# A change to a kernel

A Trainium2 kernel in raw Bass for eight cores. Each change is traced through the code before it is run; then its result is given, and at the end why.

## The inputs

From the reference program:

~~~python
D_MODEL = 1024
BATCH = 16
SEQ = 4096
DEPTH = 1
DEC_BATCH = 32
DEC_SEQ = 64
PAST_LEN = 4096
CHUNK = 64
D_MIX = D_MODEL
D_A = D_MIX // 2
D_B = D_MIX - D_A
D_IN = 2 * D_A + 3 * D_B
CONV_A_WIDTH = 31
CONV_B_WIDTH = 3
D_FF = -(-8 * D_MODEL // (3 * 256)) * 256
EPS = 1e-6
kernel_name = "hybrid_conformer_shortconv_stream_step"
def setup_inputs(seed: int = 0) -> dict:
    key = jax.random.key(seed)
    ks = jax.random.split(key, 20)
    n = jax.random.normal
    f32 = jnp.float32
    return {
        "x_prompt": n(ks[0], (BATCH, SEQ, D_MODEL), f32),
        "x_sample": n(ks[1], (DEC_BATCH, DEC_SEQ, D_MODEL), f32),
        "cache_conv_a": 0.5 * n(ks[2], (DEPTH, DEC_BATCH, CONV_A_WIDTH - 1, D_A), f32),
        "cache_conv_b": 0.5 * n(ks[3], (DEPTH, DEC_BATCH, CONV_B_WIDTH - 1, D_B), f32),
        "norm_mix_pre": 1.0 + 0.01 * n(ks[4], (DEPTH, D_MODEL), f32),
        "norm_mix_post": 1.0 + 0.01 * n(ks[5], (DEPTH, D_MODEL), f32),
        "w_in": n(ks[6], (DEPTH, D_MODEL, D_IN), f32) * D_MODEL ** -0.5,
        "conv_a_w": n(ks[7], (DEPTH, CONV_A_WIDTH, D_A), f32) * CONV_A_WIDTH ** -0.5,
        "conv_a_b": 0.01 * n(ks[8], (DEPTH, D_A), f32),
        "conv_a_ln_g": 1.0 + 0.01 * n(ks[9], (DEPTH, D_A), f32),
        "conv_a_ln_b": 0.01 * n(ks[10], (DEPTH, D_A), f32),
        "conv_b_w": n(ks[11], (DEPTH, CONV_B_WIDTH, D_B), f32) * CONV_B_WIDTH ** -0.5,
        "w_out": n(ks[12], (DEPTH, D_MIX, D_MODEL), f32) * D_MIX ** -0.5,
        "norm_ffn_pre": 1.0 + 0.01 * n(ks[13], (DEPTH, D_MODEL), f32),
        "norm_ffn_post": 1.0 + 0.01 * n(ks[14], (DEPTH, D_MODEL), f32),
        "w_gate_up": n(ks[15], (DEPTH, D_MODEL, 2 * D_FF), f32) * D_MODEL ** -0.5,
        "w_down": n(ks[16], (DEPTH, D_FF, D_MODEL), f32) * D_FF ** -0.5,
    }
~~~

## The kernel

This version passes the check below. Parts that the changes do not touch are left out, as marked.

~~~python
import numpy as np
import concourse.bass as bass
import concourse.mybir as mybir
from concourse.bass_utils import run_bass_kernel_spmd
F32 = mybir.dt.float32
BF16 = mybir.dt.bfloat16
AF = mybir.ActivationFunctionType
ALU = mybir.AluOpType
D = 1024
DA = 512
DB = 512
DIN = 2560
DFF = 2816
KA = 31
KB = 3
EPS = 1e-6
NDC = 8
NFC = 22
NPAR = 37
RING = 8
NTMP = 9
N_CORES = 8
E_ORDER = [0, 4, 1, 5, 2, 6, 3, 7, 12, 16, 8, 13, 17, 9, 14, 18, 10, 15, 19, 11]
class _Op:
    __slots__ = ("eng", "fn", "deps", "idx", "signal", "dma_slot", "dma_val", "waits", "sigval")
class Prog:
    ENGS = ("pe", "act", "dve", "pool", "sp")
    def __init__(self):
        self.ops = {e: [] for e in self.ENGS}
        self.lastw = {}
        self.readers = {}
        self.dma_cnt = {}
    def op(self, eng, fn, reads=(), writes=(), dma_slot=None):
        o = _Op()
        o.eng = eng
        o.fn = fn
        o.idx = len(self.ops[eng])
        o.signal = False
        deps = []
        for r in reads:
            w = self.lastw.get(r)
            if w is not None:
                deps.append(w)
        for r in writes:
            w = self.lastw.get(r)
            if w is not None:
                deps.append(w)
            deps.extend(self.readers.get(r, ()))
        o.deps = deps
        if dma_slot is not None:
            c = self.dma_cnt.get(dma_slot, 0) + 1
            self.dma_cnt[dma_slot] = c
            o.dma_slot = dma_slot
            o.dma_val = 16 * c
            tok = ("dma", dma_slot, 16 * c)
        else:
            o.dma_slot = None
            o.dma_val = 0
            tok = ("eng", eng, o.idx)
        for r in reads:
            self.readers.setdefault(r, []).append(tok)
        for r in writes:
            self.lastw[r] = tok
            self.readers[r] = []
        self.ops[eng].append(o)
        return o
    def finalize(self):
        for e in self.ENGS:
            seen = {}
            for o in self.ops[e]:
# ... lines 71 to 89 left out
                for de, di in need_eng.items():
                    seen[de] = di
                    waits.append(("eng", de, di))
                    self.ops[de][di].signal = True
                for slot, val in need_dma.items():
                    seen[("dma", slot)] = val
                    waits.append(("dma", slot, val))
                o.waits = waits
        for e in self.ENGS:
# ... lines 99 to 103 left out
    def emit_engine(self, e, eng, esem, dsem):
        for o in self.ops[e]:
            for w in o.waits:
                if w[0] == "eng":
                    eng.wait_ge(esem[w[1]], self.ops[w[1]][w[2]].sigval)
                else:
                    eng.wait_ge(dsem[w[1]], w[2])
            ins = o.fn(eng)
            if o.dma_slot is not None:
                ins.then_inc(dsem[o.dma_slot], 16)
            elif o.signal:
                ins.then_inc(esem[e], 1)
class _Psum:
    def __init__(self):
        self.held = [False] * 8
        self.stamp = [0] * 8
        self.clock = 0
    def alloc1(self):
        free = [b for b in range(8) if not self.held[b]]
        assert free, "out of PSUM banks"
        b = min(free, key=lambda k: self.stamp[k])
        self.held[b] = True
        return b
    def alloc_pair(self):
        free = [b for b in range(0, 8, 2) if not self.held[b] and not self.held[b + 1]]
        assert free, "out of PSUM bank pairs"
        b = min(free, key=lambda k: max(self.stamp[k], self.stamp[k + 1]))
        self.held[b] = self.held[b + 1] = True
        return b
    def release(self, *banks):
        for b in banks:
            assert self.held[b]
            self.held[b] = False
            self.clock += 1
            self.stamp[b] = self.clock
def build_program(NP, SEQ, NS, LS=64):
    assert SEQ % 512 == 0 and (NS * LS) % 128 == 0 and NS * (KA - 1) <= 128
    nc = bass.Bass("TRN2", target_bir_lowering=False)
    P = Prog()
    PS = _Psum()
    def din(name, shape, dt=F32):
        return nc.dram_tensor(name, list(shape), dt, kind="ExternalInput").ap()
    def dout(name, shape, dt=F32):
        return nc.dram_tensor(name, list(shape), dt, kind="ExternalOutput").ap()
# ... lines 148 to 171 left out
    ws_in = nc.dram_tensor("ws_in", [10, 128, 2048], BF16, kind="Internal").ap()
    ws_gu = nc.dram_tensor("ws_gu", [NFC, 128, 2048], BF16, kind="Internal").ap()
    ws_dn = nc.dram_tensor("ws_dn", [12, 128, 2048], BF16, kind="Internal").ap()
    from contextlib import ExitStack
    es = ExitStack()
    def sb(name, shape, dt=F32):
        return es.enter_context(nc.sbuf_tensor(name, list(shape), dt))
# ... lines 179 to 184 left out
    gb_t = [sb(f"gb{i}", [128, D]) for i in range(2)]
# ... lines 186 to 193 left out
    cv_ext = sb("cv_ext", [128, 4, 516])
# ... lines 195 to 203 left out
    ps = es.enter_context(nc.psum_tensor("ps", [128, 4096], F32))
    def bank(b, n=512):
        return ps[:, b * 512:b * 512 + n]
    cnt = {"tmp": 0, "st": 0, "st4": 0}
    tmp_pinned = set()
    def new_tmp(pin=False):
        while True:
            i = cnt["tmp"] % NTMP
            cnt["tmp"] += 1
            if i not in tmp_pinned:
                break
        if pin:
            tmp_pinned.add(i)
        return tmp_t[i], ("tmp", i)
    def new_st():
        i = cnt["st"] % 64
        cnt["st"] += 1
        return st[:, i:i + 1], ("st", i)
    def new_st4():
        i = cnt["st4"] % 16
        cnt["st4"] += 1
        return st4[:, 4 * i:4 * i + 4], ("st4", i)
# ... lines 226 to 244 left out
    ST_IN = [("act", 0), ("act", 1), ("h", 0), ("h", 1)]
    ncnv = {"in": 0, "gu": 0}
    late_stores = []
    LATE = [3]
    pending = []
    gpool = {"ap": [("act", 0), ("act", 1)], "pos": 0, "split": ["act"]}
    def set_pool(ap, split=None):
        gpool["ap"] = ap
        gpool["pos"] = 0
        gpool["split"] = split if split is not None else (["act", "act", "act", "pool"] if len(ap) == 4 else ["act"])
    def pool_of(kind, b):
        x = [("x", 2 * b.buf), ("x", 2 * b.buf + 1)]
        return {"pre": [("act", 0), ("act", 1)], "mid": x + [("act", 0)], "D": x + [("xnT", 0), ("xn", 0)]}[kind]
    stored = set()
    def cast_stage(rs):
        for item in list(pending):
            if rs is None or any(r in rs for r in item[0]):
                pending.remove(item)
                item[1]()
    def convert(kind, idx, slot, keep, pos):
# ... lines 265 to 273 left out
        src = w_in_v if kind == "in" else w_gu_v
# ... lines 275 to 288 left out
        def store():
            P.op("sp", lambda e: e.dma_start(out=ws[idx], in_=dst[:, :]),
                 reads=[dst_r] + outs, writes=[w], dma_slot=("wst", slot))
        def cast():
# ... lines 293 to 304 left out
            if keep:
                late_stores.append((slot, store))
                stored.add((kind, idx))
        if kind == "in" and idx < 4:
            cast()
        else:
            pending.append((srs, cast, slot, pos))
        return outs
    def free_slot(slot):
        while any(v[0] == slot for v in late_stores):
            late_stores.pop(0)[1]()
    def flush_stores():
        while late_stores:
            late_stores.pop(0)[1]()
    class Ring:
        def __init__(self, seq):
            self.seq = seq
            self.pos = 0
            self.used = 0
            self.next = 0
            self.extra = {}
            self.turn = {}
        def emit(self):
# ... lines 328 to 330 left out
            slot = n % RING
            if kind != "dn" and (kind, idx) not in stored:
                turn = self.turn.get(kind, {}).get(idx, 0)
                if kind == "gu":
                    self.turn.setdefault(kind, {})[idx] = turn + 1
                self.extra[n] = convert(kind, idx, slot, kind == "in" or turn >= (idx // 2 + 1) % 2, n)
            else:
                if kind != "gu":
                    flush_stores()
                free_slot(slot)
                src = {"in": ws_in, "gu": ws_gu, "dn": ws_dn}[kind][idx]
                cols = 1024 if kind == "dn" and idx % 6 == 5 else 2048
                parts = [("ringp", slot, dc) for dc in range(NDC)]
                P.op("sp", lambda e: e.dma_start(out=ring[slot][:, 0:cols], in_=src[:, 0:cols]),
                     reads=[("ws", kind, idx)], writes=[("ring", slot)] + parts, dma_slot=("ring", slot))
                self.extra[n] = parts
        def fill(self):
            while self.pos < min(self.used + RING, len(self.seq), self.limit):
                self.emit()
                if self.lag is not None:
                    for item in list(pending):
                        if item[3] <= self.pos - 1 - self.lag:
                            pending.remove(item)
                            item[1]()
        limit = 0
        lag = None
        def get(self, kind, idx):
            n = self.next
            assert self.seq[n] == (kind, idx), (self.seq[n], kind, idx)
            self.next += 1
            assert self.pos > n
            slot = n % RING
            for item in list(pending):
                if item[2] == slot:
                    pending.remove(item)
                    item[1]()
            return ring[slot], [("ring", slot)] + self.extra[n]
        def done(self, k):
            self.used += k
            self.fill()
    IN_COLS = [0, 512, 256, 768, 1536, 2048, 1024, 1792, 2304, 1280]
    P.op("sp", lambda e: e.dma_start(out=ident_f[:], in_=ident_in[:, :]), writes=["ident_f"], dma_slot="c0")
    pstage, pstage_r = new_tmp()
    P.op("sp", lambda e: e.dma_start(out=pstage[0:KA, :], in_=conv_a_w[:, :]), writes=[pstage_r], dma_slot="c2")
    P.op("sp", lambda e: e.dma_start(out=pstage[31:32, :], in_=conv_a_b[:, :]), writes=["ps1"], dma_slot="c3")
    P.op("sp", lambda e: e.dma_start(out=pstage[32:33, :], in_=ln_g[:, :]), writes=["ps2"], dma_slot="c4")
    P.op("sp", lambda e: e.dma_start(out=pstage[33:34, :], in_=ln_b[:, :]), writes=["ps3"], dma_slot="c5")
    P.op("sp", lambda e: e.dma_start(out=pstage[34:37, :], in_=conv_b_w[:, :]), writes=["ps4"], dma_slot="c6")
    gstage, gstage_r = new_tmp()
    for k, g in enumerate((g_pre1, g_pre2)):
        P.op("sp", lambda e, k=k, g=g: e.dma_start(out=gstage[k * NDC:(k + 1) * NDC, 0:128],
# ... lines 382 to 387 left out
    def load_gb():
        for i, g in enumerate((g_post1, g_post2)):
            P.op("act", lambda e, i=i, g=g: e.dma_start(out=gb_t[i][:], in_=g[0, :].partition_broadcast(128)),
                 writes=[("gb", i)], dma_slot=("c1", i))
    tb = PS.alloc1()
    def _ptr(e):
        ins = None
        for c in range(4):
            ins = e.transpose(out=bank(tb)[:, c * 64:c * 64 + NPAR], in_=pstage[0:NPAR, c * 128:(c + 1) * 128],
                              identity=ident_f[0:NPAR, 0:NPAR])
        ins = e.transpose(out=bank(tb)[:, 256:272], in_=gstage[0:16, 0:128], identity=ident_f[0:16, 0:16])
        return ins
    P.op("pe", _ptr, reads=[pstage_r, "ps1", "ps2", "ps3", "ps4", "ident_f", gstage_r, ("gs", 0), ("gs", 1)], writes=[("ps", tb)])
    P.op("dve", lambda e: e.tensor_copy(out=gT[:], in_=bank(tb)[:, 256:272]), reads=[("ps", tb)], writes=["gT"])
    P.op("dve", lambda e: e.tensor_copy(out=pT[:], in_=bank(tb)[:, 0:256].rearrange("p (c k) -> p c k", k=64)[:, 0:4, 0:NPAR]),
         reads=[("ps", tb)], writes=["pT"])
    P.op("dve", lambda e: e.tensor_scalar(out=pT[:, :, 0:KA], in0=pT[:, :, 0:KA], scalar1=0.5, scalar2=None, op0=ALU.mult),
         reads=["pT"], writes=["pT"])
    PS.release(tb)
    def prep_out(after):
        for q in range(2):
            P.op("pool", lambda e, q=q: e.dma_start(out=wo_sb[:, 4 * q:4 * q + 4, :], in_=w_out_v[:, 4 * q:4 * q + 4, :]),
                 reads=after, writes=[("wo", q)], dma_slot=("prep_out", q))
    def prep_dn(after):
        for half in range(2):
            for q in range(6):
                nfc = 4 if q < 5 else 2
                P.op("pool", lambda e, half=half, q=q, nfc=nfc: e.dma_start(
                    out=ws_dn_v[half * 6 + q, :, 0:nfc, :], in_=w_dn_v[:, 4 * q:4 * q + nfc, half * 512:(half + 1) * 512]),
                    reads=after, writes=[("ws", "dn", half * 6 + q)], dma_slot=("prep_dn", half * 6 + q))
    def rstd(ss, ss_r, n=1, en="pool"):
        r, r_r = new_st4()
        if en == "act":
# ... lines 421 to 423 left out
            return r, r_r
        t, t_r = new_st4()
        P.op("pool", lambda e: e.tensor_scalar(out=t[:, 0:n], in0=ss[:, 0:n], scalar1=EPS, scalar2=None, op0=ALU.add),
             reads=[ss_r], writes=[t_r])
        P.op("pool", lambda e: e.tensor_tensor(out=r[:, 0:n], in0=t[:, 0:n], in1=neghalf[:, 0:1].broadcast_to([128, n]), op=ALU.pow),
             reads=[t_r, "neghalf"], writes=[r_r])
        return r, r_r
    def norm_tr(xn, xn_r, dstT, dst_name, tt):
        b = PS.alloc1()
        pb = bank(b).bitcast(BF16)
        def _tr(e):
            ins = None
            for c in range(NDC):
                ins = e.transpose(out=pb[:, c * 128:(c + 1) * 128], in_=xn[:, c * 128:(c + 1) * 128], identity=ident_b[:])
            return ins
        P.op("pe", _tr, reads=[xn_r, "ident_b"], writes=[("ps", b)])
        P.op("act", lambda e: e.activation(out=dstT[:, :, tt * 128:(tt + 1) * 128],
                                           in_=pb.rearrange("p (c t) -> p c t", t=128), func=AF.Copy),
             reads=[("ps", b)], writes=[(dst_name, tt)])
        PS.release(b)
    def dma_tr(xn, xn_r, dstT, dst_name, tt):
        P.op("sp", lambda e: e.dma_start_transpose(out=dstT[:, :, tt * 128:(tt + 1) * 128], in_=xn),
             reads=[xn_r], writes=[(dst_name, tt)], dma_slot=("tr", dst_name, tt))
    class Blk:
        pass
    def make_blocks():
        blks = []
        for s in range(NP):
            nb = SEQ // 512
            for k in range(nb):
                b = Blk()
                b.kind = "p"
                b.nseg, b.L, b.TT = 1, 512, 4
                b.first, b.last = (k == 0), (k == nb - 1)
                b.seqs = [s]
                b.xrows = [x_p[s, k * 512 + t * 128:k * 512 + (t + 1) * 128, :] for t in range(4)]
                b.yrows = [y_p[s, k * 512 + t * 128:k * 512 + (t + 1) * 128, :] for t in range(4)]
                blks.append(b)
        xs = x_s.rearrange("s t d -> (s t) d")
        ys = y_s.rearrange("s t d -> (s t) d")
        spb = 512 // LS
        for k0 in range(0, NS, spb):
# ... lines 466 to 469 left out
            b.TT = b.nseg * LS // 128
            b.first, b.last = True, True
            b.seqs = list(range(k0, k0 + b.nseg))
            b.xrows = [xs[k0 * LS + t * 128:k0 * LS + (t + 1) * 128, :] for t in range(b.TT)]
            b.yrows = [ys[k0 * LS + t * 128:k0 * LS + (t + 1) * 128, :] for t in range(b.TT)]
            blks.append(b)
        for i, b in enumerate(blks):
            b.bi = i
# ... lines 478 to 485 left out
        return blks
    blocks = make_blocks()
    nblk = len(blocks)
    def aview(buf, c, b, lo, n, hist):
        w = hist + b.L
        v = buf[:, c, 0:b.nseg * w].rearrange("p (s l) -> p s l", s=b.nseg)
        return v[:, :, lo:lo + n]
    def nview(ap2d, b):
        return ap2d.rearrange("p (s l) -> p s l", s=b.nseg)
    def load_x(b, q="act"):
        for tt in range(b.TT):
            P.op(q, lambda e, tt=tt: e.dma_start(out=x_t[b.buf][:, tt, :], in_=b.xrows[tt]),
                 writes=[("x", b.buf, tt)], dma_slot=("x", q, b.buf, tt))
    def phase_hist(b):
        if not b.first:
            return
        if b.kind == "p":
            for c in range(4):
                P.op("pool", lambda e, c=c: e.memset(aview(a_ext, c, b, 0, KA - 1, KA - 1), 0.0), writes=[("ahist", c)])
                P.op("pool", lambda e, c=c: e.memset(aview(cv_ext, c, b, 0, KB - 1, KB - 1), 0.0), writes=[("bhist", c)])
            return
        s0, ns = b.seqs[0], b.nseg
        for (cache, K1, buf, hname) in ((cache_a, KA - 1, a_ext, "ahist"), (cache_b, KB - 1, cv_ext, "bhist")):
            stg, stg_r = b.cst[hname]
            rows = ns * K1
            tb1 = PS.alloc1()
            def _tr(e, stg=stg, rows=rows, tb1=tb1):
                ins = None
                for c in range(4):
                    ins = e.transpose(out=bank(tb1)[:, c * 128:c * 128 + rows], in_=stg[0:rows, c * 128:(c + 1) * 128],
                                      identity=ident_f[0:rows, 0:rows])
                return ins
# ... lines 518 to 520 left out
            for c in range(4):
                P.op("dve", lambda e, c=c, tb1=tb1, rows=rows, K1=K1, buf=buf, gain=gain: e.tensor_scalar(
                    out=aview(buf, c, b, 0, K1, K1),
                    in0=bank(tb1)[:, c * 128:c * 128 + rows].rearrange("p (s k) -> p s k", k=K1),
                    scalar1=gain, scalar2=None, op0=ALU.mult),
                    reads=[("ps", tb1)], writes=[(hname, c)])
            PS.release(tb1)
    def load_cache(b):
        if b.kind == "p":
            return
        s0, ns = b.seqs[0], b.nseg
        b.cst = {}
        for (cache, K1, hname) in ((cache_a, KA - 1, "ahist"), (cache_b, KB - 1, "bhist")):
            stg, stg_r = new_tmp(pin=True)
            b.cst[hname] = (stg, stg_r)
            P.op("act", lambda e, stg=stg, cache=cache, rows=ns * K1: e.dma_start(
                out=stg[0:rows, :], in_=cache[s0:s0 + ns].rearrange("s t c -> (s t) c")),
                writes=[stg_r], dma_slot=("cst", hname, b.bi))
    def phase0_sq(b):
        ss4, ss4_r = new_st4()
        for tt in range(b.TT):
            P.op("act", lambda e, tt=tt: e.activation(out=xn_t[tt], in_=x_t[b.buf][:, tt, :], func=AF.Square,
                                                      scale=1.0 / 32.0, accum_out=ss4[:, tt:tt + 1]),
                 reads=[("x", b.buf, tt)], writes=[ss4_r, ("xn", tt)])
        b.r4 = rstd(ss4, ss4_r, b.TT)
    def phase0_scale(b):
        r4, r4_r = b.r4
        for tt in range(b.TT):
            P.op("act", lambda e, tt=tt: e.activation(out=xn_t[tt], in_=x_t[b.buf][:, tt, :], func=AF.Copy,
                                                      scale=r4[:, tt:tt + 1]),
                 reads=[("x", b.buf, tt), r4_r], writes=[("xn", tt)])
    def phase0_tr(b):
        for tt in range(b.TT):
            if b.bi >= 2:
                dma_tr(xn_t[tt], ("xn", tt), b.xT, b.xTr, tt)
                continue
            norm_tr(xn_t[tt], ("xn", tt), b.xT, b.xTr, tt)
    def win_mm(b, piece, q):
        N = b.TT * 128
        bk = PS.alloc1()
        slot, srs = piece
        wv = slot.rearrange("p (dc e) -> p dc e", dc=NDC)
        def _mm(e):
            ins = None
            for dc in range(NDC):
                ins = e.matmul(out=bank(bk, N), lhsT=wv[:, dc, q * 128:(q + 1) * 128], rhs=b.xT[:, dc, 0:N],
                               start=(dc == 0), stop=(dc == NDC - 1))
            return ins
        P.op("pe", _mm, reads=srs + [(b.xTr, t) for t in range(b.TT)], writes=[("ps", bk)])
        return bk
    def p1_chunk(b, c, pv, pg, aux=None):
        N = b.TT * 128
        bv = win_mm(b, pv, c % 2)
        bg = win_mm(b, pg, c % 2)
        sg, sg_r = new_tmp()
        P.op("act", lambda e: e.activation(out=sg[:, 0:N], in_=bank(bg, N), func=AF.Tanh, scale=0.5),
             reads=[("ps", bg)], writes=[sg_r])
        if aux is None:
            dst, dst_r = aview(a_ext, c, b, KA - 1, b.L, KA - 1), [("abody", c)]
        else:
            dst, dst_r = aux[c]
        P.op("dve", lambda e: e.scalar_tensor_tensor(
            out=dst, in0=nview(sg[:, 0:N], b), scalar=1.0, in1=nview(bank(bv, N), b), op0=ALU.add, op1=ALU.mult),
            reads=[("ps", bv), sg_r], writes=dst_r)
        PS.release(bv, bg)
    def phaseA1p1(b):
        for c in range(4):
            if c % 2 == 0:
                pv, pg = W.get("in", c), W.get("in", c + 1)
            p1_chunk(b, c, pv, pg)
            if c % 2 == 1:
                W.done(2)
            yield
    def p2_get(g):
        return W.get("in", 4 + 3 * g), W.get("in", 5 + 3 * g), W.get("in", 6 + 3 * g)
    def p2_chunk(b, c, pieces, mid=None):
        N = b.TT * 128
# ... lines 598 to 600 left out
        bgc = win_mm(b, pc, q)
        if mid is not None:
            mid(c)
        bgb = win_mm(b, pg, q)
        vs, vs_r = new_tmp()
        P.op("act", lambda e: e.activation(out=vs[:, 0:N], in_=bank(bvv, N), func=AF.Copy),
             reads=[("ps", bvv)], writes=[vs_r])
        P.op("dve", lambda e: e.tensor_tensor(
            out=aview(cv_ext, c, b, KB - 1, b.L, KB - 1), in0=nview(bank(bgc, N), b), in1=nview(vs[:, 0:N], b), op=ALU.mult),
            reads=[("ps", bgc), vs_r], writes=[("bbody", c)])
        u, u_r = new_tmp()
        P.op("dve", lambda e: e.tensor_scalar(
            out=nview(u[:, 0:N], b), in0=aview(cv_ext, c, b, 0, b.L, KB - 1), scalar1=pT[:, c, 34:35], scalar2=None, op0=ALU.mult),
            reads=[("bbody", c), ("bhist", c), "pT"], writes=[u_r])
        for k in range(1, KB):
            P.op("dve", lambda e, k=k: e.scalar_tensor_tensor(
                out=nview(u[:, 0:N], b), in0=aview(cv_ext, c, b, k, b.L, KB - 1), scalar=pT[:, c, 34 + k:35 + k],
                in1=nview(u[:, 0:N], b), op0=ALU.mult, op1=ALU.add),
                reads=[("bbody", c), ("bhist", c), "pT", u_r], writes=[u_r])
        mh, mh_r = b.mh[c]
        P.op("dve", lambda e: e.tensor_tensor(out=mh[:, 0:N], in0=bank(bgb, N), in1=u[:, 0:N], op=ALU.mult),
             reads=[("ps", bgb), u_r], writes=[mh_r])
        PS.release(bgc, bvv, bgb)
    def phaseA1p2(b, mid=None):
        for c in range(4):
            if c % 2 == 0:
                pieces = p2_get(c // 2)
            p2_chunk(b, c, pieces, mid)
            if c % 2 == 1:
                W.done(3)
            yield
    def phase_conv(b, skew=3, pe=None, addkey=None):
        N = b.TT * 128
        acv = [nview(ac_t[:, c, 0:N], b) for c in range(4)]
        pe = pe or {}
        def first(c):
            P.op("act", lambda e: e.activation(out=acv[c], in_=aview(a_ext, c, b, 0, b.L, KA - 1), func=AF.Identity,
                                               scale=pT[:, c, 0:1], bias=pT[:, c, 31:32]),
                 reads=[("abody", c), ("ahist", c), "pT"], writes=[("ac", c)])
        def rest():
            order = [(k + skew * c - (len(pe[c][1]) if c == 0 and c in pe else 0), c, k) for c in range(4) for k in range(1 + (len(pe[c][1]) if c in pe else 0), KA)]
            order += [(addkey[c], c, None) for c in pe]
            for _, c, k in sorted(order, key=lambda v: v[0]):
                if k is None:
                    bk = pe[c][0]
                    P.op("dve", lambda e, c=c, bk=bk: e.tensor_tensor(out=ac_t[:, c, 0:N], in0=bank(bk, N), in1=ac_t[:, c, 0:N], op=ALU.add),
                         reads=[("ps", bk), ("ac", c)], writes=[("ac", c)])
                    PS.release(bk)
                else:
                    P.op("dve", lambda e, c=c, k=k: e.scalar_tensor_tensor(
                        out=acv[c], in0=aview(a_ext, c, b, k, b.L, KA - 1), scalar=pT[:, c, k:k + 1], in1=acv[c],
                        op0=ALU.mult, op1=ALU.add),
                        reads=[("abody", c), ("ahist", c), "pT", ("ac", c)], writes=[("ac", c)])
                yield
        return first, rest()
    def phase_tail(b, which, cs=range(4), en="pool"):
        buf, K1, body, hist = (a_ext, KA - 1, "abody", "ahist") if which == "a" else (cv_ext, KB - 1, "bbody", "bhist")
        if b.last:
            if which == "a":
                dst = na_p if b.kind == "p" else na_s
            else:
                dst = nb_p if b.kind == "p" else nb_s
            for si, s in enumerate(b.seqs):
                tb1 = PS.alloc1()
                def _t1(e, si=si, tb1=tb1):
                    ins = None
                    for c in range(4):
                        ins = e.transpose(out=bank(tb1)[0:K1, c * 128:(c + 1) * 128],
                                          in_=aview(buf, c, b, b.L, K1, K1)[:, si, :], identity=ident_f[:])
                    return ins
                P.op("pe", _t1, reads=[(body, c) for c in range(4)] + [(hist, c) for c in range(4)] + ["ident_f"],
                     writes=[("ps", tb1)])
                og, og_r = new_tmp()
                osc = 0.5 if which == "a" else 1.0
                P.op("act", lambda e, tb1=tb1, og=og, osc=osc: e.activation(out=og[0:K1, :], in_=bank(tb1)[0:K1, :], func=AF.Copy, scale=osc),
                     reads=[("ps", tb1)], writes=[og_r])
                PS.release(tb1)
                P.op("act", lambda e, s=s, og=og: e.dma_start(out=dst[s, :, :], in_=og[0:K1, :]),
                     reads=[og_r], writes=[("out", which, b.kind, s)], dma_slot=("o" + which, si))
        else:
            for c in cs:
                P.op(en, lambda e, c=c: e.tensor_copy(out=buf[:, c, 0:K1], in_=buf[:, c, b.L:b.L + K1]),
                     reads=[(body, c), (hist, c)], writes=[(hist, c)])
    def phase_ln(b):
        N = b.TT * 128
        def tadd(o, o_r, x, x_r, y, y_r):
            P.op("dve", lambda e: e.tensor_tensor(out=o, in0=x, in1=y, op=ALU.add), reads=[x_r, y_r], writes=[o_r])
        sqs = []
        for c in range(4):
            sq, sq_r = new_tmp(pin=True)
            P.op("act", lambda e, c=c, sq=sq: e.activation(out=sq[:, 0:N], in_=ac_t[:, c, 0:N], func=AF.Square),
                 reads=[("ac", c)], writes=[sq_r])
            sqs.append((sq[:, 0:N], sq_r))
        s0, s0_r = new_tmp(pin=True)
        s1, s1_r = new_tmp()
        tadd(s0[:, 0:N], s0_r, ac_t[:, 0, 0:N], ("ac", 0), ac_t[:, 1, 0:N], ("ac", 1))
        tadd(s1[:, 0:N], s1_r, ac_t[:, 2, 0:N], ("ac", 2), ac_t[:, 3, 0:N], ("ac", 3))
# ... lines 698 to 701 left out
        yield
        bm = PS.alloc_pair()
        be = bm + 1
        P.op("pe", lambda e: e.matmul(out=bank(bm, N), lhsT=ones_f[:], rhs=s0[:, 0:N], start=True, stop=True),
             reads=[s0_r, "ones_f"], writes=[("ps", bm)])
        P.op("pe", lambda e: e.matmul(out=bank(be, N), lhsT=ones_f[:], rhs=sqs[0][0], start=True, stop=True),
             reads=[sqs[0][1], "ones_f"], writes=[("ps", be)])
        for _, r in sqs:
            tmp_pinned.discard(r[1])
        tmp_pinned.discard(s0_r[1])
        msq, msq_r = new_tmp()
        P.op("act", lambda e: e.activation(out=msq[:, 0:N], in_=bank(bm, N), func=AF.Square), reads=[("ps", bm)], writes=[msq_r])
        rs, rs_r = new_tmp(pin=True)
        P.op("dve", lambda e: e.tensor_tensor(out=rs[:, 0:N], in0=bank(be, N), in1=msq[:, 0:N], op=ALU.subtract),
             reads=[("ps", be), msq_r], writes=[rs_r])
        PS.release(be)
        P.op("act", lambda e: e.activation(out=rs[:, 0:N], in_=rs[:, 0:N], func=AF.Ln, bias=eps_t[:, 0:1]),
             reads=[rs_r, "eps_t"], writes=[rs_r])
        P.op("act", lambda e: e.activation(out=rs[:, 0:N], in_=rs[:, 0:N], func=AF.Exp, scale=-0.5), reads=[rs_r], writes=[rs_r])
        yield
        for c in range(4):
            z, z_r = new_tmp()
            P.op("dve", lambda e, c=c, z=z: e.tensor_tensor(out=z[:, 0:N], in0=ac_t[:, c, 0:N], in1=bank(bm, N), op=ALU.subtract),
                 reads=[("ac", c), ("ps", bm)], writes=[z_r])
            P.op("dve", lambda e, z=z: e.tensor_tensor(out=z[:, 0:N], in0=z[:, 0:N], in1=rs[:, 0:N], op=ALU.mult),
                 reads=[z_r, rs_r], writes=[z_r])
            P.op("act", lambda e, c=c, z=z: e.activation(out=mixT[:, c, 0:N], in_=z[:, 0:N], func=AF.Silu,
                                                        scale=pT[:, c, 32:33], bias=pT[:, c, 33:34]),
                 reads=[z_r, "pT"], writes=[("mixT", c)])
            if c == 3:
                PS.release(bm)
                tmp_pinned.discard(rs_r[1])
            if c % 2 == 1:
                yield
    def hres(b, tt):
        return (b.hr, tt) if b.hr == "h" else b.hr + (tt,)
    yq = []
    def put_y():
        while yq:
            b, u = yq.pop(0)
            P.op("sp", lambda e, b=b, u=u: e.dma_start(out=b.yrows[u], in_=b.h[:, u, :]),
                 reads=[hres(b, u)], writes=[("out", "y", b.bi, u)], dma_slot=("y", u))
    def phaseB(b, en="pool"):
        T = {}
        def sa(tt):
            pb = PS.alloc_pair()
            def _mm(e):
                ins = None
                for half in range(2):
                    for cc in range(NDC):
                        m = mixT[:, cc, tt * 128:(tt + 1) * 128] if cc < 4 else b.mh[cc - 4][0][:, tt * 128:(tt + 1) * 128]
                        ins = e.matmul(out=bank(pb + half), lhsT=m, rhs=wo_sb[:, cc, half * 512:(half + 1) * 512],
                                       start=(cc == 0), stop=(cc == NDC - 1))
                return ins
# ... lines 756 to 762 left out
        def sb_(tt):
            pb, r, r_r = T[tt]
            P.op("dve", lambda e: e.scalar_tensor_tensor(
                out=b.h[:, tt, :], in0=bank(pb, 1024), scalar=r[:, 0:1], in1=gb_t[0][:], op0=ALU.mult, op1=ALU.mult),
                reads=[("ps", pb), ("ps", pb + 1), r_r, ("gb", 0)], writes=[hres(b, tt)])
            PS.release(pb, pb + 1)
            P.op("dve", lambda e: e.tensor_tensor(out=b.h[:, tt, :], in0=b.h[:, tt, :], in1=x_t[b.buf][:, tt, :], op=ALU.add),
                 reads=[hres(b, tt), ("x", b.buf, tt)], writes=[hres(b, tt)])
        def sc(tt):
            ss2, ss2_r = new_st()
            P.op("act", lambda e: e.activation(out=xn_t[tt], in_=b.h[:, tt, :], func=AF.Square,
                                               scale=1.0 / 32.0, accum_out=ss2),
                 reads=[hres(b, tt)], writes=[ss2_r, ("xn", tt)])
            T[tt] = rstd(ss2, ss2_r, 1, en)
        def sd(tt):
            r2, r2_r = T[tt]
            P.op("act", lambda e: e.activation(out=xn_t[tt], in_=b.h[:, tt, :], func=AF.Copy, scale=r2[:, 0:1]),
                 reads=[hres(b, tt), r2_r], writes=[("xn", tt)])
        if b.TT == 4:
            order = [(sa, 0), (sa, 1), (sb_, 0), (sa, 2), (sc, 0), (sb_, 1), (sc, 1), (sa, 3), (sb_, 2), (sd, 0),
# ... lines 783 to 786 left out
        for f, tt in order[:cut]:
            f(tt)
        return [lambda f=f, tt=tt: f(tt) for f, tt in order[cut:]]
    def hn_tr(b, tt):
        if tt < b.TT and b.bi >= 1:
            dma_tr(xn_t[tt], ("xn", tt), hnT, "hnT", tt)
        elif tt < b.TT:
            norm_tr(xn_t[tt], ("xn", tt), hnT, "hnT", tt)
    def phaseD(b):
        N = b.TT * 128
        for j in range(NFC):
            q = j % 2
            if q == 0:
                pg, pu = W.get("gu", j), W.get("gu", j + 1)
            pb = PS.alloc_pair()
            def _mm(e, pg=pg, pu=pu, pb=pb, q=q):
                ins = None
                for gu, pc in enumerate((pg, pu)):
                    wv = pc[0].rearrange("p (dc e) -> p dc e", dc=NDC)
                    for dc in range(NDC):
                        ins = e.matmul(out=bank(pb + gu, N), lhsT=wv[:, dc, q * 128:(q + 1) * 128], rhs=hnT[:, dc, 0:N],
                                       start=(dc == 0), stop=(dc == NDC - 1))
                return ins
            P.op("pe", _mm, reads=pg[1] + pu[1] + [("hnT", t) for t in range(b.TT)], writes=[("ps", pb), ("ps", pb + 1)])
            sg, sg_r = new_tmp()
            P.op("act", lambda e, pb=pb, sg=sg: e.activation(out=sg[:, 0:N], in_=bank(pb, N), func=AF.Silu),
                 reads=[("ps", pb)], writes=[sg_r])
            P.op("dve", lambda e, pb=pb, sg=sg, j=j: e.tensor_tensor(out=actT[:, j, 0:N], in0=bank(pb + 1, N), in1=sg[:, 0:N], op=ALU.mult),
                 reads=[("ps", pb + 1), sg_r], writes=[("actT", j)])
            PS.release(pb, pb + 1)
            if q == 1:
                W.done(2)
            yield
    def phaseE_half(b, half):
        banks = []
        for _ in range((b.TT + 1) // 2):
            p_ = PS.alloc_pair()
            banks += [p_, p_ + 1]
        for extra in banks[b.TT:]:
            PS.release(extra)
        banks = banks[:b.TT]
        for q in range(6):
            nfc = 4 if q < 5 else 2
            slot, srs = W.get("dn", half * 6 + q)
            sl = slot.rearrange("p (fc d) -> p fc d", fc=4)
            def _mm(e, q=q, nfc=nfc, sl=sl):
                ins = None
                for f in range(nfc):
                    fc = 4 * q + f
                    for tt in range(b.TT):
                        ins = e.matmul(out=bank(banks[tt]), lhsT=actT[:, fc, tt * 128:(tt + 1) * 128], rhs=sl[:, f, :],
                                       start=(fc == 0), stop=(fc == NFC - 1))
                return ins
            P.op("pe", _mm, reads=srs + [("actT", 4 * q + f) for f in range(nfc)],
                 writes=[("ps", bk) for bk in banks])
            W.done(1)
            yield
        ss, ss_r = new_st4()
        for tt in range(b.TT):
            jk, jk_r = new_tmp()
            P.op("act", lambda e, tt=tt, jk=jk: e.activation(out=jk[:], in_=bank(banks[tt]), func=AF.Square,
                                                            scale=1.0 / 32.0, accum_out=ss[:, tt:tt + 1]),
                 reads=[("ps", banks[tt])], writes=[ss_r, jk_r])
            if half == 0:
                P.op("act", lambda e, tt=tt: e.activation(out=cv_ext[:, tt, 2:514], in_=bank(banks[tt]), func=AF.Copy),
                     reads=[("ps", banks[tt]), ss_r], writes=[("bbody", tt)])
        if half == 0:
            b.ss0 = (ss, ss_r)
            PS.release(*banks)
        else:
            b.ebanks = banks
            s0, s0_r = b.ss0
            P.op("pool", lambda e: e.tensor_tensor(out=ss[:, 0:b.TT], in0=ss[:, 0:b.TT], in1=s0[:, 0:b.TT], op=ALU.add),
                 reads=[ss_r, s0_r], writes=[ss_r])
            b.er4 = rstd(ss, ss_r, b.TT)
    def phaseE_epi(b, allfirst=False):
        banks = b.ebanks
        r4, r4_r = b.er4
        ts = {}
        def stt(tt, half):
            t, t_r = new_tmp()
            r = r4[:, tt:tt + 1]
            if half == 0:
                P.op("dve", lambda e: e.scalar_tensor_tensor(
                    out=t[:], in0=cv_ext[:, tt, 2:514], scalar=r, in1=gb_t[1][:, 0:512], op0=ALU.mult, op1=ALU.mult),
                    reads=[("bbody", tt), r4_r, ("gb", 1)], writes=[t_r])
            else:
                P.op("dve", lambda e: e.scalar_tensor_tensor(
                    out=t[:], in0=bank(banks[tt]), scalar=r, in1=gb_t[1][:, 512:1024], op0=ALU.mult, op1=ALU.mult),
                    reads=[("ps", banks[tt]), r4_r, ("gb", 1)], writes=[t_r])
                PS.release(banks[tt])
            ts[tt, half] = (t, t_r)
        def add(tt, half):
            t, t_r = ts[tt, half]
            P.op("dve", lambda e: e.tensor_tensor(
                out=b.h[:, tt, half * 512:(half + 1) * 512], in0=b.h[:, tt, half * 512:(half + 1) * 512], in1=t[:], op=ALU.add),
                reads=[hres(b, tt), t_r], writes=[hres(b, tt)])
        if allfirst:
            for u in range(b.TT):
                stt(u, 1)
                tmp_pinned.add(ts[u, 1][1][1])
            yield
        for tt in range(0, b.TT, 2):
            if not allfirst:
                for u in (tt, tt + 1):
                    stt(u, 1)
                yield
            else:
                for u in (tt, tt + 1):
                    tmp_pinned.discard(ts[u, 1][1][1])
            for u in (tt, tt + 1):
                stt(u, 0)
                add(u, 1)
                add(u, 0)
                yq.append((b, u))
            if allfirst:
                put_y()
            yield
    def step(g, n=1):
        for _ in range(n):
            next(g, None)
    def drain(g):
        for _ in g:
            pass
    seq = [("in", k) for k in range(10)]
    for i in range(nblk):
        seq += [("gu", k) for k in range(NFC)] + [("dn", k) for k in range(12)]
        if i + 2 < nblk:
            seq += [("in", k) for k in range(10)]
    W = Ring(seq)
    none = iter(())
    NLATE = 2
    def run(fs):
        for f in fs:
            f()
    PET = {0: list(range(1, 9)), 3: list(range(1, 21))}
    def diag(c, k):
        n = k - 1
        if c == 0:
            return (mixT[:, 0:4, :].rearrange("p j t -> p (j t)").bitcast(F32)[:, n * 128:(n + 1) * 128],
                    [("mixT", n // 2), ("dg", c, k)])
        if n < 12:
            ap = actT[:, 16:22, :].rearrange("p j t -> p (j t)").bitcast(F32)
            return ap[:, n * 128:(n + 1) * 128], [("actT", 16 + n // 2), ("dg", c, k)]
        return gb_t[0][:, (n - 12) * 128:(n - 11) * 128], [("gb", 0), ("dg", c, k)]
    def build_diags():
        for c in PET:
            for k in PET[c]:
                ap, rs = diag(c, k)
                P.op("dve", lambda e, ap=ap, c=c, k=k: e.tensor_scalar(out=ap, in0=ident_f[:], scalar1=pT[:, c, k:k + 1], scalar2=None, op0=ALU.mult),
                     reads=["ident_f", "pT"], writes=[rs[1]])
    def pe_conv(bk, c, ks):
        def _mm(e):
            ins = None
            for k in ks:
                ins = e.matmul(out=bank(bk), lhsT=diag(c, k)[0], rhs=a_ext[:, c, k:k + 512],
                               start=(k == PET[c][0]), stop=(k == PET[c][-1]))
            return ins
        rs = [r for k in ks for r in diag(c, k)[1]]
        P.op("pe", _mm, reads=rs + [("abody", c), ("ahist", c)], writes=[("ps", bk)])
    def startup():
        b0, b1 = blocks[0], blocks[1]
        LATE[0] = 9
        load_x(b0, "sp")
# ... lines 951 to 962 left out
        flush_stores()
        pbk = {0: PS.alloc1(), 3: PS.alloc1()}
        first, conv = phase_conv(b0, 5, {c: (pbk[c], PET[c]) for c in PET}, {0: 18.5, 3: 99})
        P1 = [W.get("in", k) for k in range(4)]
        for c in range(4):
            p1_chunk(b0, c, P1[c // 2 * 2], P1[c // 2 * 2 + 1])
            first(c)
            step(conv, (4, 5, 7, 0)[c])
            if c == 2:
                phase0_sq(b1)
# ... lines 973 to 979 left out
        pe_conv(pbk[3], 3, PET[3][:10])
        step(conv, 31)
        aux = []
        for c in range(4):
            ap = h_t[:, c // 2, (c % 2) * 512:(c % 2) * 512 + 512]
            aux.append((nview(ap, b1), [("h", c // 2), ("hx", c)] if c % 2 == 0 else [("hx", c)]))
        for c in range(4):
            p1_chunk(b1, c, P1[c // 2 * 2], P1[c // 2 * 2 + 1], aux)
            step(conv, 4)
        prep_out([("actT", 8)])
        cast_stage(None)
# ... lines 991 to 994 left out
        for c in range(2):
            p2_chunk(b0, c, P2)
            phase_tail(b0, "b", [c], "dve")
            step(conv, 2)
        cast_stage(None)
        gpool["split"] = ["pool"]
        P2b = p2_get(1)
        for c in range(2, 4):
            p2_chunk(b0, c, P2b)
            phase_tail(b0, "b", [c], "dve")
            step(conv, 2)
        pe_conv(pbk[3], 3, PET[3][10:])
        load_gb()
# ... lines 1008 to 1010 left out
        flush_stores()
        drain(conv)
        phase_tail(b0, "a", range(4), "dve")
        ln = phase_ln(b0)
        step(ln, 2)
        for c in range(4):
            dst = aview(a_ext, c, b1, KA - 1, b1.L, KA - 1)
            P.op("dve", lambda e, dst=dst, c=c: e.tensor_copy(out=dst, in_=aux[c][0]),
                 reads=[("h", c // 2), ("hx", c)], writes=[("abody", c)])
        drain(ln)
        for c in range(2):
            p2_chunk(b1, c, P2)
        cast_stage(None)
        first, b1.conv = phase_conv(b1)
        for c in range(4):
            first(c)
        btail = phaseB(b0, "act")
        p2_chunk(b1, 2, P2b)
        run(btail)
        step(b1.conv, 3)
        p2_chunk(b1, 3, P2b)
        step(b1.conv, 3)
        LATE[0] = 3
        set_pool(pool_of("D", b0))
        W.done(3)
        W.lag = 3
        for tt in range(b0.TT):
            hn_tr(b0, tt)
        phase_tail(b1, "b")
    def driver():
        startup()
        epi = none
        for i in range(nblk):
            cur = blocks[i]
            b = blocks[i + 1] if i + 1 < nblk else None
            nb = blocks[i + 2] if i + 2 < nblk else None
            conv = b.conv if b is not None else none
            ln = none
            early = b is not None and nb is None
            late = i < NLATE
            if i < NLATE:
                cast_stage([("actT", j) for j in range(NFC)])
            if nb is not None and not late:
                load_x(nb)
            for j, _ in enumerate(phaseD(cur)):
                if b is not None and b.last and j == 3:
                    phase_tail(b, "b")
                if b is None:
                    step(epi)
                step(conv, 8 if early else ((2 if j < 8 else 4) if i == 0 else 4))
                if early and j >= 16:
                    if j == 16:
                        drain(conv)
                        phase_tail(b, "a")
                        ln = phase_ln(b)
                    step(ln)
                if nb is not None and late and j == 17:
                    cast_stage(None)
                    flush_stores()
                    load_x(nb, "sp")
                if nb is not None and j == (20 if late else 7):
                    phase0_sq(nb)
                if nb is not None and not late and j == 13:
                    phase0_scale(nb)
                if nb is not None and not late and j == 15:
                    phase0_tr(nb)
            set_pool(pool_of("pre", cur))
            for j, _ in enumerate(phaseE_half(cur, 0)):
                step(conv, 7 if i == 0 else 4)
                if nb is not None and late and j == 0:
                    phase0_scale(nb)
                if nb is not None and late and j == 3:
                    phase0_tr(nb)
            drain(conv)
            if b is not None and not early:
                if not b.last:
                    phase_tail(b, "a")
                ln = phase_ln(b)
            if early:
                drain(ln)
                run(phaseB(b))
            for j, _ in enumerate(phaseE_half(cur, 1)):
                if j >= 1:
                    step(ln)
                if early and j >= 3 and j - 3 < b.TT:
                    hn_tr(b, j - 3)
                if b is not None and not early and b.last and j == 3:
                    phase_tail(b, "a")
                if nb is not None and j == 3:
                    load_cache(nb)
            drain(ln)
            epi = phaseE_epi(cur, nb is None)
            if nb is None:
                step(epi)
                if b is None:
                    drain(epi)
                    put_y()
                continue
            for _ in phaseA1p1(nb):
                step(epi)
                step(ln)
            drain(epi)
            drain(ln)
            phase_hist(nb)
            first, nb.conv = phase_conv(nb)
            for c in range(4):
                first(c)
            put_y()
            btail = phaseB(b)
            set_pool(pool_of("mid", b))
            for c, _ in enumerate(phaseA1p2(nb)):
                if c == 0:
                    run(btail)
                    for tt in range(4):
                        hn_tr(b, tt)
                step(nb.conv, (0, 2, 3, 3)[c])
                if c == 2:
                    set_pool(pool_of("D", b))
            if not nb.last:
                phase_tail(nb, "b")
    driver()
    out_res = [r for r in P.lastw if isinstance(r, tuple) and r and r[0] == "out"]
    P.op("sp", lambda e: e.nop(), reads=out_res)
    P.finalize()
    dma_slots = list(P.dma_cnt.keys())
    esem = {e: es.enter_context(nc.semaphore(f"sem_{e}")) for e in Prog.ENGS}
    dsem = {s: es.enter_context(nc.semaphore(f"dsem_{i}")) for i, s in enumerate(dma_slots)}
    with nc.Block() as block:
        @block.tensor
        def _(e):
            P.emit_engine("pe", e, esem, dsem)
        @block.scalar
        def _(e):
            P.emit_engine("act", e, esem, dsem)
        @block.vector
        def _(e):
            P.emit_engine("dve", e, esem, dsem)
        @block.gpsimd
        def _(e):
            P.emit_engine("pool", e, esem, dsem)
        @block.sync
        def _(e):
            P.emit_engine("sp", e, esem, dsem)
    es.close()
    return nc
def make_in_maps(n_cores, inputs, NP, NS):
    f = lambda a: np.ascontiguousarray(np.asarray(a, dtype=np.float32))
    ident = np.eye(128, dtype=np.float32)
    maps = []
    for c in range(n_cores):
        m = {
            "x_p": f(inputs["x_prompt"][c * NP:(c + 1) * NP]),
            "x_s": f(inputs["x_sample"][c * NS:(c + 1) * NS]),
            "cache_a": f(inputs["cache_conv_a"][0, c * NS:(c + 1) * NS]),
            "cache_b": f(inputs["cache_conv_b"][0, c * NS:(c + 1) * NS]),
            "g_pre1": f(inputs["norm_mix_pre"]),
            "g_post1": f(inputs["norm_mix_post"]),
            "g_pre2": f(inputs["norm_ffn_pre"]),
            "g_post2": f(inputs["norm_ffn_post"]),
            "w_in": f(inputs["w_in"][0]),
            "w_out": f(inputs["w_out"][0]),
# ... lines 1172 to 1179 left out
        }
        maps.append(m)
    return maps
def gather(results, n_cores):
    cat = lambda k: np.concatenate([np.asarray(results[c][k], dtype=np.float32) for c in range(n_cores)], axis=0)
    return (cat("y_p"), cat("y_s"), cat("na_p")[None], cat("nb_p")[None], cat("na_s")[None], cat("nb_s")[None])
def kernel(**inputs):
    B, SEQ = inputs["x_prompt"].shape[0], inputs["x_prompt"].shape[1]
    BS, LS = inputs["x_sample"].shape[0], inputs["x_sample"].shape[1]
    NP, NS = B // N_CORES, BS // N_CORES
    nc = build_program(NP, SEQ, NS, LS)
    in_maps = make_in_maps(N_CORES, inputs, NP, NS)
    res = run_bass_kernel_spmd(nc, in_maps, core_ids=list(range(N_CORES)))
    return gather(res.results, N_CORES)
~~~

## The check

Each version is built for the chip and then run in the instruction-level simulator with its race detector on. The run must end, and the outputs must be finite and agree with the reference within bounds. A version can fail by a data race, a semaphore race, a deadlock, NaN or inf, wrong values, a read of memory that it has not written, or a refusal by the build. The simulator fills memory that was never written with NaN and refuses most reads of bytes that still belong to an earlier tile.

## Change 1, to the kernel above

~~~diff
--- before.py
+++ after.py
@@ -842,14 +842,31 @@
             W.done(1)
             yield
         ss, ss_r = new_st4()
+        jks = []
         for tt in range(b.TT):
             jk, jk_r = new_tmp()
             P.op("act", lambda e, tt=tt, jk=jk: e.activation(out=jk[:], in_=bank(banks[tt]), func=AF.Square,
                                                             scale=1.0 / 32.0, accum_out=ss[:, tt:tt + 1]),
                  reads=[("ps", banks[tt])], writes=[ss_r, jk_r])
+            jks.append(jk_r)
             if half == 0:
                 P.op("act", lambda e, tt=tt: e.activation(out=cv_ext[:, tt, 2:514], in_=bank(banks[tt]), func=AF.Copy),
                      reads=[("ps", banks[tt]), ss_r], writes=[("bbody", tt)])
+        if b is blocks[-1]:
+            if half == 0:
+                b.fg = {}
+            for tt in range(b.TT):
+                if half == 0:
+                    src, src_r = cv_ext[:, tt, 2:514], ("bbody", tt)
+                else:
+                    src, src_r = bank(banks[tt]), ("ps", banks[tt])
+                t, t_r = new_tmp(pin=True)
+                P.op("dve", lambda e, src=src, t=t: e.tensor_tensor(
+                    out=t[:], in0=src, in1=gb_t[1][:, half * 512:half * 512 + 512], op=ALU.mult),
+                    reads=[src_r, ("gb", 1), jks[tt]], writes=[t_r])
+                b.fg[tt, half] = (t, t_r)
+            if half == 1:
+                PS.release(*banks)
         if half == 0:
             b.ss0 = (ss, ss_r)
             PS.release(*banks)
@@ -899,9 +916,18 @@
                 add(u, 1)
                 add(u, 0)
                 yq.append((b, u))
-            if allfirst:
-                put_y()
             yield
+    def final_epi(b):
+        r4, r4_r = b.er4
+        for tt in range(b.TT):
+            for half in (1, 0):
+                t, t_r = b.fg[tt, half]
+                hv = b.h[:, tt, half * 512:(half + 1) * 512]
+                P.op("dve", lambda e, t=t, hv=hv, tt=tt: e.scalar_tensor_tensor(
+                    out=hv, in0=t[:], scalar=r4[:, tt:tt + 1], in1=hv, op0=ALU.mult, op1=ALU.add),
+                    reads=[t_r, r4_r, hres(b, tt)], writes=[hres(b, tt)])
+            yq.append((b, tt))
+            put_y()
     def step(g, n=1):
         for _ in range(n):
             next(g, None)
@@ -1057,6 +1083,8 @@
                     phase_tail(b, "b")
                 if b is None:
                     step(epi)
+                    if j in (8, 12):
+                        put_y()
                 step(conv, 8 if early else ((2 if j < 8 else 4) if i == 0 else 4))
                 if early and j >= 16:
                     if j == 16:
@@ -1092,19 +1120,20 @@
             for j, _ in enumerate(phaseE_half(cur, 1)):
                 if j >= 1:
                     step(ln)
-                if early and j >= 3 and j - 3 < b.TT:
-                    hn_tr(b, j - 3)
+                if early and j == 1:
+                    for tt in range(b.TT):
+                        hn_tr(b, tt)
                 if b is not None and not early and b.last and j == 3:
                     phase_tail(b, "a")
                 if nb is not None and j == 3:
                     load_cache(nb)
             drain(ln)
+            if b is None:
+                final_epi(cur)
+                continue
             epi = phaseE_epi(cur, nb is None)
             if nb is None:
                 step(epi)
-                if b is None:
-                    drain(epi)
-                    put_y()
                 continue
             for _ in phaseA1p1(nb):
                 step(epi)
@@ -1123,7 +1152,7 @@
                     run(btail)
                     for tt in range(4):
                         hn_tr(b, tt)
-                step(nb.conv, (0, 2, 3, 3)[c])
+                step(nb.conv, 0 if nb is blocks[-1] else (0, 2, 3, 3)[c])
                 if c == 2:
                     set_pool(pool_of("D", b))
             if not nb.last:
~~~

### Trace

1. Hunks in order.
   - `phaseE_half`: collects `jks`. For `blocks[-1]`, DVE multiplies of `cv_ext` (half 0) or the PSUM bank (half 1) by `gb_t[1]` go into pinned tmps `b.fg`. The banks are released at half 1.
   - `phaseE_epi`: `put_y()` is removed from the `allfirst` path.
   - `final_epi`: new. In-place `scalar_tensor_tensor` on `b.h`, then `put_y()` per tt.
   - Driver, `phaseD` loop: `put_y()` at j 8 and 12 when `b is None`.
   - Driver, half 1: the `hn_tr` calls for an early `b` all move to j == 1.
   - Driver end: the last block calls `final_epi` instead of `phaseE_epi`.
   - Middle: no conv steps in `phaseA1p2` for the last `nb`.

2. Shapes. NP = 2 and SEQ = 4096 give 16 prompt blocks with TT 4. NS = 4 and LS = 64 give 256 tokens, one sample block with 4 sequences and TT 2. So nblk = 17 and the last index is 16. Parts of `make_blocks` are left out, so TT 4 for the last block is checked too where it matters.

3. Do pinned tmps run out and make `new_tmp` loop for ever? Block 15's `phaseE_epi(cur, True)` pins 4. In `phaseD(16)`, the epi step at j = 0 discards two and the step at j = 1 discards the other two. The `phase_ln` pins are all discarded by its last part. At block 16 half 0, two jk tmps are taken and two fg tmps pinned. At half 1, two jk are taken and two more fg pinned, making 4 of 9. Even if the two cache stages stayed pinned (the lines in `phase_hist` are left out), that is 6 of 9. With TT 4 the fg pins reach 8 of 9, and the last t still finds a slot because 7 are pinned before it. The loop always ends.

4. Can a t alias a jk in a harmful way? With TT 2 and at least 7 free slots at half 1, the jk and t slots differ. With TT 4 at half 1, five slots are free: t0 takes the fifth and t1 takes jk0's. The ACT Square writing jk0 is then `lastw` for that name, so the DVE write carries that dependency. A later `jks[tt]` read whose last writer is already a DVE op inherits the wait that op made, as DVE works its queue in order. Aliasing is harmless.

5. PSUM bank conflict: at half 1 the DVE reads `bank(banks[tt])`, which ACT also reads with Square. Two reads get no edge from the tracker through `("ps", bk)`. The Trainium skill's PSUM page says that even a ScalarE read beside a VectorE read of one bank and quadrant raises a collision. The new op has `reads=[src_r, ("gb", 1), jks[tt]]`. `jks[tt]` was last written by the Square on exactly that bank, so DVE waits for its completion. Square of tt = 1 beside DVE on tt = 0 touches another bank. At half 0 DVE reads `cv_ext` in SBUF after the ACT copy wrote `("bbody", tt)`. Each multiply has one PSUM input at most, which is legal. Closed by `jks[tt]`.

6. Bank release. With TT 2, `alloc_pair` yields one pair with no extras. `if half == 1: PS.release(*banks)` frees both once, because `phaseE_epi` no longer runs for this block and the half 0 release is on its separate branch. No assertion trips. No later PSUM allocation follows: `final_epi` touches only SBUF.

7. Names and closures. `src` and `t` are bound as defaults, and `half` is constant within a call. `b.fg` is created at half 0 and filled at `[tt, 0]`, then `[tt, 1]`. `final_epi` reads both keys for every tt. `b.er4` is set in the half 1 else branch, before `drain(ln)` and `final_epi`. Its st4 entry has no successors that could wrap 16 slots.

8. Arithmetic. Old: (y · r) · g + h. New: (y · g) · r + h. The columns match: half 0 uses `gb_t[1][:, 0:512]` and half 1 uses 512:1024, with h cut by the same half. The sum of squares still comes from the raw y. Only rounding differs. `out` and `in1` are the same view, element on element, so there is no shifted overlap.

9. Is block 15's y stored too late? Its `epi` puts four entries in `yq` by j = 1, and `put_y()` at j = 8 emits all four; j = 12 finds the list empty. Could its h be overwritten first? `phaseB(16)` was already emitted in iteration 15, before block 15's epilogue still added into its own h, so the two h areas must differ in the passing code. Between j = 1 and j = 8 `phaseD` writes actT and tmps, and ring loads write ring slots. Nothing prints a write to that h. Entries are not lost.

10. Semaphore `("y", u)`: block 15's store for u = 0, 1 and then block 16's share a slot. Could a wait be met by mixed increments? After both are issued, the printed consumer is the last nop, which reads all output names. Block 16's token has the higher value on slots 0 and 1; slots 2 and 3 have block 15 last. The merging of values is in `finalize`'s left-out lines, but `need_dma` holds one value per slot, so the wait is on one total. No later writer waits on block 15's intermediate value. Block 14's stores, if waited on by `phaseB(16)` writes, are waited on by DVE before DVE makes block 15's final h, so no younger increment precedes that wait.

11. Moved `hn_tr`. Iteration 15 has `run(phaseB(b))` before half 1, so `xn_t[0..1]` are scaled before j = 1. hnT's readers, `phaseD(15)` matmuls, are emitted earlier and enter the write's deps. Transposes stay on the SP queue with their per-tt slots, so no second transpose stream appears. SP may stall later ring loads behind the xn wait, but that wait points at ACT work emitted earlier. Each printed dependency points to an earlier emitted op, so no cycle forms.

12. Conv shift. The sample block's conv has 4 × 30 = 120 steps, and 8 fewer are taken in `phaseA1p2`. Iteration 15 steps 8 per j: 16 trips give 128 before the j = 16 step, then `drain(conv)` runs before `phase_tail(b, "a")` and `phase_ln`. All taps are emitted before `ac_t` is read. a_ext is not rewritten meanwhile.

13. Removed `drain(epi)` and `put_y()` at the end: `final_epi` puts each tt in `yq` and flushes it, so all output names exist before `out_res` is gathered. Iteration 16's older epi finished at j = 1. The h write has RAW deps on t, r4 and `hres`; how `finalize` places same-engine waits is left out, but the names are complete.

14. Weighing: no fault found. The riskiest new access is the DVE read of the half 1 bank beside ACT's Square, and `jks[tt]` in its read list closes it. The remaining doubt is the left-out code around block layout and waits. The forecast is a pass.

Verdict before the run: it passes the check (chance of passing: 91 in 100).

### Result

The version passed the check. It also gave the right result on a Trainium2 chip.

## Why change 1 passed

A near version failed with a data race:

~~~text
PsumBankConflict: PSUM bank conflict (core 0): DVE READ(ps) and the earlier Activation READ(ps) both use PSUM bank 4, partitions 0-31, and nothing orders them: the earlier instruction is Activation instruction #1634 and engine DVE is only synchronized with Activation instructions through #1633.
Prior Instruction I-19118 : ACT Activation out=[dt.float32@tmp0_set:[[512, 128], [1, 512]], dt.float32@st4_set+16:[[64, 128], [1, 1]]] in=[dt.float32@ps_set+2048:[[4096, 128], [1, 512]], 0, 0.03125, 0] func=ActivationFunctionType.Square  update:S[sem_act]++1
[cut]
~~~

From that version to this one:

~~~diff
--- before.py
+++ after.py
@@ -843,4 +843,5 @@
             yield
         ss, ss_r = new_st4()
+        jks = []
         for tt in range(b.TT):
             jk, jk_r = new_tmp()
@@ -848,4 +849,5 @@
                                                             scale=1.0 / 32.0, accum_out=ss[:, tt:tt + 1]),
                  reads=[("ps", banks[tt])], writes=[ss_r, jk_r])
+            jks.append(jk_r)
             if half == 0:
                 P.op("act", lambda e, tt=tt: e.activation(out=cv_ext[:, tt, 2:514], in_=bank(banks[tt]), func=AF.Copy),
@@ -862,5 +864,5 @@
                 P.op("dve", lambda e, src=src, t=t: e.tensor_tensor(
                     out=t[:], in0=src, in1=gb_t[1][:, half * 512:half * 512 + 512], op=ALU.mult),
-                    reads=[src_r, ("gb", 1)], writes=[t_r])
+                    reads=[src_r, ("gb", 1), jks[tt]], writes=[t_r])
                 b.fg[tt, half] = (t, t_r)
             if half == 1:
~~~

The riskiest place is half 1 of the last block, where a DVE `tensor_tensor` reads `bank(banks[tt])` while ACT's Square reads the same bank. In `Prog.op` a read depends only on `lastw`, so two readers of `("ps", banks[tt])` get no edge. Both could follow the PE write together. The PSUM page counts a ScalarE read beside a VectorE read of one bank and quadrant as a collision.

The change orders them through the Square's SBUF output. The Square writes `jk_r`, `jks.append(jk_r)` keeps the name, and `reads=[src_r, ("gb", 1), jks[tt]]` makes DVE wait for the Square of the same tt.

The near version differs only in lacking that name. Its message shows an ACT Square reading `ps_set+2048`, which is bank 4 at 512 columns per bank, with `st4_set+16`, column 0 of an `st4` entry, hence tt = 0. DVE was synchronized with Activation only through #1633, one short of #1634. The DVE instruction's printout is cut; it is likely the new multiply at half 1, since at half 0 its source is `cv_ext`.

In the old epilogue the DVE bank read also took `r4_r`, which descends from `ss_r`, written by all the Squares. The new multiply no longer needs `r4`, so it lost that protection and `jks[tt]` replaces it.

The trace in hindsight. The forecast was right. Step 5 decided it: it saw that two reads make no edge, and closed the pair with `jks[tt]`. The near run confirms that cause.



Steps 2, 9, 10 and 13 rested partly on left-out lines: the block layout, the placement of `b.h`, and how `finalize` merges and places waits. In step 4 "at least 7 free slots" assumes that the cache stages are unpinned. With them still pinned it would be 5, and the two jk and two t slots would still differ.

The pass settles those doubts for this build: no race, hang or wrong value arose from `b.h`, the shared `("y", u)` slots or the moved `hn_tr` calls. The separate chip run gave the right result.

To carry over. When a read of a PSUM bank no longer waits for the value that used to order it, check that read against the other engine's reads of that bank. This tracker gives read–read pairs no edge, so some written name must link them.
